# A change to a kernel

A Trainium2 kernel in raw Bass. Each change is traced through the code before it is run; then its result is given, and at the end why.

## The inputs

From the reference program:

~~~python
D_MODEL = 1024
BATCH = 1
SEQ = 512
DEPTH = 1
GRID_W = 64
CTX_LEN = 256
GLA_HEADS = 4
GLA_DK = 64
GLA_DV = 128
GLA_KEY = GLA_HEADS * GLA_DK
GLA_VAL = GLA_HEADS * GLA_DV
GLA_RANK = 16
GLA_CHUNK = 64
GATE_NORMALIZER = 16.0
POOL_WINDOWS = (2, 4, 8, 16)
POOL_GROUPS = 4
POOL_CH = 128
POOL_WIDTH = POOL_GROUPS * POOL_CH
N_BRANCHES = 2
N_EXPERTS = 16
D_EXPERT = 1024
EC_CAPACITY = 2
EPS = 1e-6
CTX_COLS = (GLA_KEY, GLA_VAL, GLA_RANK, GLA_RANK)
N_CTX_COLS = GLA_KEY + GLA_VAL + 2 * GLA_RANK
ALL_COLS = (N_CTX_COLS, GLA_KEY, GLA_VAL, POOL_WIDTH, N_BRANCHES * D_MODEL)
D_IN = N_CTX_COLS + GLA_KEY + GLA_VAL + POOL_WIDTH + N_BRANCHES * D_MODEL
DEPTH_2 = 2
HEAD_DIM = 64
ROPE_THETA = 10000.0
NORM_EPS = 1e-6
QUERY_BLOCK = 128
N_MEM = 256
SWA_HEADS = 8
SWA_KV_HEADS = 2
SWA_WINDOW = 128
NSA_HEADS = 8
NSA_KV_GROUPS = 2
NSA_CMP_BLOCK = 32
NSA_CMP_STRIDE = 16
NSA_SEL_BLOCK = 64
NSA_N_SEL = 16
NSA_WINDOW = 512
NSA_FORCE_BONUS = 1e4
MLA_HEADS = 8
N_BRANCH = 3
def setup_inputs(seed=0):
    out = dict(first_inputs(seed))
    for name, value in second_inputs(seed + 1).items():
        if name != "x":
            out[name + "_2"] = value
    return out
def setup_inputs(seed=0):
    import zlib
    import numpy as np
    out = dict(_drawn_inputs(seed))
    spreads = {}
    factors = {'ctx': 2.72,
     'c_ctx': 3.761,
     'norm1_g': 6.382,
     'norm2_g': 7.023,
     'b_decay': 6.935,
     'gla_norm_g': 8.0,
     'swa_sinks_2': 5.187,
     'nsa_pe_k_2': 8.0,
     'nsa_pe_v_2': 2.712,
     'mla_q_norm_2': 4.65,
     'mla_kv_norm_2': 2.802,
     'norm_xattn_2': 3.425}
    for name, (base, spread) in spreads.items():
        noise = np.random.default_rng([zlib.crc32(name.encode()), seed]).standard_normal(out[name].shape)
        drawn = base * np.exp(spread * noise) if base else spread * noise
        out[name] = jnp.asarray(drawn.astype(out[name].dtype))
    for name, factor in factors.items():
        out[name] = (out[name] * factor).astype(out[name].dtype)
    return out
~~~

## The kernel

This version passes the check below. Parts that the changes do not touch are left out, as marked.

~~~python
from contextlib import ExitStack
import concourse.bass as bass
from concourse import mybir
import numpy as np
F32 = mybir.dt.float32
I32 = mybir.dt.int32
U32 = mybir.dt.uint32
ALU = mybir.AluOpType
ACT = mybir.ActivationFunctionType
AX = mybir.AxisListType
P = 128
T, D, CTX, MEM = 512, 1024, 256, 256
KD, TT = D // P, T // P
DKH, DV, CHUNK = 64, 128, 64
WINDOWS = (2, 4, 8, 16)
ROWS, COLS = T // 64, 64
E, CAP, FE = 16, 2 * T // 16, 1024
# ... lines 18 to 23 stand in the diff
EPS = 1e-6
MASKED = -1e30
# ... lines 26 to 35 left out
def numbered(stages):
    first, n = {}, 0
    for name, count in stages:
        first[name] = n
        n += count
    return first, n
ONE, N_ONE = numbered([
    ("rms_x", 1), ("rms_c", 1), ("ada", 1), ("adaT", 1), ("pool", 4), ("k", 4), ("r", 2), ("q", 2), ("v", 2),
    ("poolw", 4), ("zk", 24), ("kv", 22), ("s", 16), ("rms_o", 4), ("merge", 32), ("out", 8),
# ... lines 45 to 55 stand in the diff
LAST_DOWN = max(t for t in range(8) if (LAY["down"] + t) % BANKS == 0)
def rope_order(n):
# ... lines 58 to 63 left out
def columns(parts):
    at, n = {}, 0
    for name, width in parts:
# ... lines 67 to 74 stand in the diff
PR1, N_PR1 = columns([("ada_b", 48), ("g1", 8), ("g2", 8), ("b_decay", 4), ("gn", 1), ("pool_scale", 4),
                      ("gf", 8), ("gfinal", 8), ("wup", 512), ("wrouter", 128), ("poolw", 512), ("c2", 16)])
PR2, N_PR2 = columns([("norm_mix", 8), ("norm_x", 8), ("norm_mem", 8), ("norm_ffn", 8), ("qn", 3), ("kvn", 2),
                      ("sinks", 8), ("pek", 32), ("pev", 32), ("w2k", P), ("w2v", P)])
def constants():
    c = np.zeros((P, N_CST), np.float32)
    r = np.arange(P)
    def put(arr, at, name, v):
        o, w = at[name]
        arr[:, o:o + w] = v
# ... lines 85 to 88 left out
    perm = np.zeros((P, P), np.float32)
    for m in range(P):
        perm[(m // 64) * 64 + (m % 64 + 32) % 64, m] = 1.0
    put(c, CST, "perm", perm)
    perm = np.zeros((P, P), np.float32)
    for m in range(64, 96):
        perm[64 + (m - 64 + 16) % 32, m] = 1.0
# ... lines 96 to 103 stand in the diff
    put(c, CST, "freqM", np.where((r >= 64) & (r < 96), f[r % 16], 0.0)[:, None])
    put(c, CST, "sign", np.where(r % 64 < 32, -1.0, 1.0)[:, None])
    put(c, CST, "signM", np.where(r % 32 < 16, -1.0, 1.0)[:, None])
    put(c, CST, "eps", EPS)
    c1 = np.zeros((P, N_CS1), np.float32)
    same = (r[:, None] // CHUNK) == (r[None, :] // CHUNK)
# ... lines 110 to 125 left out
def two_blocks(nc, stream, xT_d, ctxT_d, memT_d, pos_d, cst_d, cs1_d, cse_d, inv_d, pr1_d, pr2_d, out_d):
    ctx = ExitStack()
    with ctx:
        def sb(name, shape, dt=F32):
            return ctx.enter_context(nc.sbuf_tensor(name, shape, dt))
        def sem(name):
            return ctx.enter_context(nc.semaphore(name))
# ... lines 133 to 135 left out
        cst = sb("cst", [P, N_CST])
# ... lines 137 to 142 left out
        bank = ctx.enter_context(nc.psum_tensor("bank", [P, 8, 512], F32))
        ARENA = 28096
        arena = sb("arena", [P, ARENA])
        where = [0]
        def carve(n, dims=None, **sizes):
            a = arena[:, where[0]:where[0] + n]
            where[0] += n
            assert where[0] <= ARENA, where[0]
            return a.rearrange(dims, **sizes) if dims else a
# ... lines 152 to 185 left out
        where[0] = moe_from
# ... lines 187 to 195 left out
        rows = carve(4 * T, "p (a t) -> p a t", a=4)
# ... lines 197 to 201 left out
        where[0] = 0
        cosT, sinT, cosM, sinM = [carve(T) for _ in range(4)]
        pr2 = carve(N_PR2)
        Q = carve(4096, "p (m t) -> p m t", m=8)
        K = carve(4096, "p (m t) -> p m t", m=8)
        V = carve(2048)
        vtok = V[:, 0:TT * 408].rearrange("p (m n) -> p m n", m=TT)
# ... lines 209 to 226 stand in the diff
        hm = Q[:, 4:8, :].rearrange("p k t -> p (k t)").rearrange("p (k t) -> p k t", k=KD)
        mem = lat[:, 0:4, :].rearrange("p k t -> p (k t)").rearrange("p (k t) -> p k t", k=KD)
        def c_(name):
            o, w = CST[name]
            return cst[:, o:o + w]
# ... lines 232 to 234 left out
        def p2(name, i=None):
            o, w = PR2[name]
            return pr2[:, o:o + w] if i is None else pr2[:, o + i:o + i + 1]
# ... lines 238 to 241 left out
        slot_read = sem("slot_read")
# ... lines 243 to 251 left out
        made2, taken2 = sem("made2"), sem("taken2")
# ... lines 253 to 280 left out
        a_turned, aT_ready = sem("a_turned"), sem("aT_ready")
# ... lines 282 to 290 stand in the diff
        kheads_made = sem("kheads_made")
        out_sem = sem("out_sem")
        out_ready = sem("out_ready")
        class Numbers:
            def __init__(self, first, made_sem, taken_sem, base):
                self.first, self.made_sem, self.taken_sem, self.base = first, made_sem, taken_sem, base
            def no(self, name, t=0):
                return self.first[name] + t
            def bank(self, n):
                return bank[:, BANK0 + n % BANKS, :]
            def wait_made(self, eng, n):
                eng.wait_ge(self.made_sem, self.base + n + 1)
            def wait_taken(self, eng, n):
# ... lines 304 to 356 stand in the diff
            def wait_free(s):
# ... lines 358 to 373 left out
        def _(pe):
# ... lines 375 to 399 left out
            def mm(out, lhsT, rhs, start, stop, loose=False, free=True):
                ins = pe.matmul(out, lhsT, rhs, start=start, stop=stop, skip_group_check=loose)
                if W.owed and free and not stop:
                    ins.then_inc(slot_read, W.owed)
                    W.owed = 0
                return ins
# ... lines 406 to 476 left out
            def values(n, m):
# ... lines 478 to 646 left out
            for pair in range(E // 2):
# ... lines 648 to 661 left out
                for half in range(2):
                    pe.wait_ge(a_ready, pair * 2 + (half + 1))
# ... lines 664 to 676 left out
            for l in range(LAYERS):
                N[0] = Numbers(LAY, made2, taken2, l * N_LAY)
                no = N[0].no
                ub = l * N_UNITS
                sq0 = l * SQ_LAYER + SQ_ONE
                def rope(name, n_tiles, rhs, nk, perm, raw, m=P, normed=None):
                    for i, (what, j) in enumerate(rope_order(n_tiles)):
                        if what == "raw":
                            gemm(no(name, i), rhs, nk, normed=normed if i == 0 else None)
                        else:
                            b = begin(no(name, i))
                            N[0].wait_taken(pe, no(name, rope_order(n_tiles).index(("raw", j))))
# ... lines 689 to 737 stand in the diff
                        gemm(no(f"merge{b_no}", 2 * t + 1), lambda k: OT[:, k, :], 4)
                pe.wait_ge(x_made, l * KD + LAST_DOWN + 1)
                rms_sum(no("rms_mix"), sq0, KD)
# ... lines 741 to 749 left out
                for i in range(2):
                    b = begin(no("cmp", i))
                    pe.wait_ge(blocks_made, l * 2 + i + 1)
                    for j in range(32):
                        ins = mm(b[:, 0:NCMP], W.tile(), cmpb[:, j, :], j == 0, j == 31)
                    ins.then_inc(made2, 1)
# ... lines 756 to 764 stand in the diff
                for j in range(5):
# ... lines 766 to 771 left out
                mm(b, c_("permM"), lat[:, 5, :], True, True).then_inc(made2, 1)
# ... lines 773 to 781 left out
                N[0].wait_taken(pe, no("merge2", 15))
# ... lines 783 to 812 left out
        def _(act):
# ... lines 814 to 897 left out
            def take_xs(pair):
                for half in range(2):
                    act.wait_ge(xs_made, 2 * pair + half + 1)
                    act.activation(xsT[:, pair % 2, 4 * half:4 * half + 4, :].rearrange("p k c -> p (k c)"),
                                   bank[:, half, :], ACT.Copy).then_inc(xs_taken, 1)
            take_xs(0)
            for pair in range(E // 2):
                for half in range(2):
                    act.wait_ge(gate_made, pair * 2 + (half + 1))
                    act.activation(sg[:, half, :], bank[:, half, :], ACT.Silu).then_inc(silu_made, 1)
                if pair < E // 2 - 1:
                    take_xs(pair + 1)
                for half in range(2):
                    act.wait_ge(a_turned, pair * 2 + (half + 1))
                    act.activation(aT[:, 4 * half:4 * half + 4, :].rearrange("p k c -> p (k c)"),
                                   bank[:, 4 + half, :], ACT.Copy).then_inc(aT_ready, 1)
# ... lines 914 to 917 left out
            for l in range(LAYERS):
                N = Numbers(LAY, made2, taken2, l * N_LAY)
                no = N.no
                ub = l * N_UNITS
# ... lines 922 to 956 stand in the diff
                inv_root(N, no("rms_mix"), 0, D)
                N.wait_taken(act, no("v", 3))
                act.activation(sgate, vtok[:, :, 384:408], ACT.Sigmoid).then_inc(sgate_made, 1)
# ... lines 960 to 969 stand in the diff
                squares(lambda k: lat[:, k, :], 3, sq0 + 8, ready=lambda k: N.wait_taken(act, no("lat", k)))
# ... lines 971 to 986 left out
                squares(lambda k: x[:, k, :], KD, sq0 + 29, ready=lambda k: N.wait_taken(act, no("xo", k)))
# ... lines 988 to 994 left out
            act.activation(rstd[:, 0, :], rstd[:, 0, :], ACT.Exp, scale=-0.5).then_inc(rstd_made, 1)
# ... lines 996 to 1000 left out
        def _(pool):
# ... lines 1002 to 1005 left out
            for g, w in enumerate(WINDOWS):
                pool.wait_ge(pool_in, g + 1)
                u = pu[g].rearrange("p (r c) -> p r c", r=ROWS)
                src, at, lo = u, 0, 0
                s = 1
                lo, hi = 0, 80
                while s < w:
                    dst = pa[at][:, 0:640].rearrange("p (r c) -> p r c", r=ROWS)
# ... lines 1014 to 1017 left out
                    src, at, s = dst, 1 - at, 2 * s
                base = [pa[i].rearrange("p (r c) -> p r c", c=80)[:, :, 0:64] for i in range(2)]
                if at == 1:
# ... lines 1021 to 1023 left out
                    src = keep
# ... lines 1025 to 1028 left out
                src, at, s, lo, hi = base[0], 1, 1, 0, 24
                while s < w:
                    dst = base[at]
# ... lines 1032 to 1035 left out
                    src, at, s = dst, 1 - at, 2 * s
# ... lines 1037 to 1041 left out
        def _(dve):
# ... lines 1043 to 1045 left out
            def take(N, n, out, src=None, m=P, width=512):
                N.wait_made(dve, n)
                dve.tensor_copy(out, N.bank(n)[0:m, 0:width] if src is None else src).then_inc(N.taken_sem, 1)
# ... lines 1049 to 1181 left out
            def merge(N, name, t, i, first, gate_no):
# ... lines 1183 to 1187 left out
                half = sig[:, (i // 2) % 2, :]
# ... lines 1189 to 1251 left out
            take(N, n1("slotT"), slot_tok,
                 src=N.bank(n1("slotT"))[:, 0:TT * E].rearrange("p (m e) -> p m e", m=TT))
# ... lines 1254 to 1293 left out
            def spread(pair):
                for t in range(8):
                    dve.wait_ge(spread_made, 8 * pair + t + 1)
                    dve.scalar_tensor_tensor(out=x[:, t, :], in0=bank[:, 4 + t % 2, :], scalar=mods[:, 40 + t, 0:1],
                                             in1=x[:, t, :], op0=ALU.mult, op1=ALU.add).then_inc(spread_taken, 1)
            for pair in range(E // 2):
                if pair:
                    choose(pair - 1)
                for half in range(2):
                    dve.wait_ge(up_made, pair * 2 + (half + 1))
                    dve.wait_ge(silu_made, pair * 2 + (half + 1))
# ... lines 1305 to 1310 left out
                for half in range(2):
                    dve.wait_ge(y_made, pair * 2 + (half + 1))
# ... lines 1313 to 1318 left out
            norm(lambda k: x[:, k, :], lambda k: x[:, k, :], lambda k: p1("gf", k), 0, KD, inc=x_made)
# ... lines 1320 to 1325 stand in the diff
                ub = l * N_UNITS
                rs = l * R_LAYER + R_ONE
                def rope(name, n_tiles, raw, out, cos_, sin_, scaled, factor):
                    order = rope_order(n_tiles)
                    for i, (what, j) in enumerate(order):
# ... lines 1331 to 1333 left out
                        if what == "raw":
                            dve.tensor_scalar(raw(j), N.bank(n), factor if j < scaled else 1.0, None, ALU.mult
                                              ).then_inc(taken2, 1)
                            dr()
                            dve.tensor_tensor(rope1[:, j % 2, :], raw(j), cos_, ALU.mult)
                        else:
                            dve.tensor_tensor(rope2, N.bank(n), sin_, ALU.mult)
                            dr()
# ... lines 1342 to 1422 stand in the diff
                     lambda j: (Q[:, j, :] if j < 4 else K[:, 0, :]), cosT, sinT, 4, HD ** -0.5)
                for m in range(TT):
                    take(N, no("v", m), vtok[:, m, :], width=408)
# ... lines 1426 to 1434 left out
                def blocks(i, name):
                    src = K[:, 2 + i, :]
                    win = bass.AP(tensor=src.tensor, offset=src.offset, ap=[list(src.ap[0]), [1, 32], [16, NCMP]])
                    dve.tensor_tensor(cmpb, win, p2(name).rearrange("p (j o) -> p j o", o=1)
                                      .to_broadcast([P, 32, NCMP]), ALU.add).then_inc(blocks_made, 1)
                blocks(0, "pek")
                rope("b_fm", 6, lambda j: (Q[:, j, :] if j < 4 else K[:, j - 4, :]),
# ... lines 1442 to 1449 stand in the diff
                for j in range(5):
                    take(N, no("lat", j), lat[:, j, :])
# ... lines 1452 to 1462 left out
                dve.tensor_tensor(lat[:, 5, :], rope1[:, 0, :], rope2, ALU.add).then_inc(taken2, 1)
# ... lines 1464 to 1493 left out
                    dve.tensor_scalar(Q[:, j, :], N.bank(no("xq", j)), P ** -0.5, None, ALU.mult).then_inc(taken2, 1)
# ... lines 1495 to 1510 left out
def weight_stream(w):
    stream = np.zeros((SLOTS, P, SLOT * P), np.float32)
    at = [0]
    def put(block, tiles=1):
        s, c = divmod(at[0], SLOT)
        stream[s, 0:block.shape[0], c * P:c * P + block.shape[1]] = block
        at[0] += tiles
    def fm(m, c0, k=KD, width=P):
        for i in range(k):
            put(m[P * i:P * i + P, c0:c0 + width])
# ... lines 1521 to 1526 left out
        at[0] = slots * SLOT
# ... lines 1528 to 1557 left out
        for half, name in ((0, "w_gate_e"), (0, "w_up_e"), (1, "w_gate_e"), (1, "w_up_e"),
                           (0, "w_down_e"), (1, "w_down_e")):
# ... lines 1560 to 1562 left out
    for l in range(LAYERS):
# ... lines 1564 to 1566 left out
        def head_pairs(c0):
# ... lines 1568 to 1576 stand in the diff
        merge(0, "w_br_a_2")
        fm(win, 1280)
        fm(win, 1408)
# ... lines 1580 to 1593 left out
        for hh in range(HEADS):
            fm(w["mla_w_q_b_2"][l], MLA_D * hh, 3, MLA_D)
        for hh in range(HEADS):
# ... lines 1597 to 1619 left out
def small_weights(w):
    p1 = np.zeros((P, N_PR1), np.float32)
    def put(arr, at, name, v):
        o, n = at[name]
        arr[:, o:o + n] = v
# ... lines 1625 to 1635 left out
    p2 = np.zeros((LAYERS, P, N_PR2), np.float32)
# ... lines 1637 to 1647 left out
def kernel(**inputs):
# ... lines 1649 to 1652 left out
    p1, p2 = small_weights(w)
# ... lines 1654 to 1661 left out
    args = [nc.dram_tensor(name, a.shape, mybir.dt.from_np(a.dtype), kind="ExternalInput").ap()
            for name, a in arrays.items()]
    args.append(nc.dram_tensor("outT", (P, KD, T), F32, kind="ExternalOutput").ap())
# ... lines 1665 to 1667 left out
~~~

## The check

Each version is built for the chip and then run in the instruction-level simulator with its race detector on. The run must end, and the outputs must be finite and agree with the reference within bounds. A version can fail by a data race, a semaphore race, a deadlock, NaN or inf, wrong values, a read of memory that it has not written, or a refusal by the build. The simulator fills memory that was never written with NaN and refuses most reads of bytes that still belong to an earlier tile.

## Change 1, to the kernel above

~~~diff
--- before.py
+++ after.py
@@ -18,6 +18,7 @@
 LAYERS = 2
 HEADS, HD = 8, 64
 NCMP = (T - 32) // 16 + 1
+CB = 32
 FF = 2816
 NFF = FF // P
 MLA_D, MLA_R, MLA_C = 96, 384, 256
@@ -45,11 +46,11 @@
     ("rms_2", 1), ("h2k", 8), ("logits", 1), ("affT", 1), ("slotT", 1),
     ("rms_f", 1)])
 LAY, N_LAY = numbered([
-    ("rms_mix", 1), ("a_fm", 10), ("v", 4), ("ot0", 4), ("merge0", 16),
-    ("kcvc", 2), ("b_fm", 12), ("cmp", 4), ("ot1", 4), ("merge1", 16),
+    ("rms_mix", 1), ("a_fm", 10), ("v", 4), ("merge0", 16),
+    ("kcvc", 2), ("b_fm", 12), ("cmp", 4), ("merge1", 16),
     ("lat", 5), ("rms_q", 1), ("rms_kv", 1), ("kr", 2), ("q_fm", 16), ("k_fm", 8), ("v_mla", 4),
-    ("ot2", 4), ("rms_m", 1), ("merge2", 16), ("out", 8),
-    ("rms_x", 1), ("xk", 4), ("xv", 2), ("xq", 4), ("ot3", 4), ("xo", 8),
+    ("rms_m", 1), ("merge2", 16), ("out", 8),
+    ("rms_x", 1), ("xk", 4), ("xv", 2), ("xq", 4), ("xo", 8),
     ("rms_f", 1), ("gu", 2 * NFF), ("down", 8)])
 BANKS = 3
 BANK0 = 5
@@ -67,8 +68,8 @@
         at[name] = (n, width)
         n += width
     return at, n
-CST, N_CST = columns([("ident", P), ("ones", P), ("causal", P), ("recent", P), ("perm", P), ("permM", P),
-                      ("cmp_add", TT * NCMP), ("cmp_mul", TT * NCMP), ("freq", 1), ("freqM", 1),
+CST, N_CST = columns([("ident", P), ("ones", P), ("recent", P), ("causal", P), ("perm", P), ("permM", P),
+                      ("cmp_add", TT * CB), ("freq", 1), ("freqM", 1),
                       ("sign", 1), ("signM", 1), ("eps", 1)])
 CS1, N_CS1 = columns([("maskf", P), ("maskb", P), ("scan", 768)])
 CSE, N_CSE = columns([("iota", CAP), ("cidx", 1), ("pairsel", 8 * P)])
@@ -96,8 +97,9 @@
     put(c, CST, "permM", perm)
     t = np.arange(T).reshape(TT, P)
     ok = (16 * np.arange(NCMP)[None, None, :] + 31) <= t[:, :, None]
-    put(c, CST, "cmp_add", np.where(ok, 0.0, MASKED).transpose(1, 0, 2).reshape(P, -1))
-    put(c, CST, "cmp_mul", ok.astype(np.float32).transpose(1, 0, 2).reshape(P, -1))
+    add = np.full((TT, P, CB), MASKED / 10, np.float32)
+    add[:, :, 0:NCMP] = np.where(ok, 0.0, MASKED)
+    put(c, CST, "cmp_add", add.transpose(1, 0, 2).reshape(P, -1))
     f = (np.float32(10000.0) ** (-np.arange(32, dtype=np.float32) / np.float32(32))).astype(np.float32)
     put(c, CST, "freq", f[r % 32][:, None])
     f = (np.float32(10000.0) ** (-np.arange(16, dtype=np.float32) / np.float32(16))).astype(np.float32)
@@ -209,18 +211,19 @@
         vmla = V.rearrange("p (m n) -> p m n", m=TT)
         lat = carve(3072, "p (m t) -> p m t", m=6)
         OT = carve(2048, "p (m t) -> p m t", m=4)
-        otok = carve(1024, "p (b n) -> p b n", b=2)
-        probs = carve(3 * T, "p (b n) -> p b n", b=3)
-        probsT = carve(3 * T, "p (b n) -> p b n", b=3)
+        probs = carve(3 * 2 * T, "p (b g n) -> p b g n", b=3, g=2)
+        probsT = carve(2 * 2 * T, "p (b g n) -> p b g n", b=2, g=2)
         rope1 = carve(2 * T, "p (b n) -> p b n", b=2)
         rope2 = carve(T)
         sgate = carve(TT * 24, "p (m n) -> p m n", m=TT)
         cmpb = carve(32 * NCMP, "p (j c) -> p j c", j=32)
-        cmp1 = carve(4 * 32, "p (b n) -> p b n", b=4)
-        vcmp = carve(P)
-        small = carve(6 * 8, "p (a n) -> p a n", a=6)
-        nmax, nbias, den, esink, rden, coef = [small[:, i, :] for i in range(6)]
-        nsink = carve(8)
+        cmp_hid = carve(CB)
+        cmp_hid4 = carve(4 * CB, "p (t c) -> p t c", t=4)
+        kcmp = carve(CB)
+        vcmp = carve(4 * P, "p (t d) -> p t d", t=4)
+        nbias = carve(4 * 8, "p (b n) -> p b n", b=4)
+        den = carve(4 * 8, "p (b n) -> p b n", b=4)
+        rden = carve(4 * 8, "p (b n) -> p b n", b=4)
         tables = arena[:, 0:4 * T]
         tables_early = h[:, 0:4, :].rearrange("p k t -> p (k t)")
         act_ff = arena[:, N_PR2 + 4 * T:N_PR2 + 4 * T + NFF * T].rearrange("p (f t) -> p f t", f=NFF)
@@ -282,9 +285,9 @@
         x_made = sem("x_made")
         ang_made, sin_made = sem("ang_made"), sem("sin_made")
         layer_done = sem("layer_done")
-        scored, biased, exped, cmp_masked = sem("scored"), sem("biased"), sem("exped"), sem("cmp_masked")
-        turned, turned_out, pv_made, o_taken = sem("turned"), sem("turned_out"), sem("pv_made"), sem("o_taken")
-        tok_done = sem("tok_done")
+        scored, biased, exped, scaled = sem("scored"), sem("biased"), sem("exped"), sem("scaled")
+        turned, turned_out, pv_made, o_out = sem("turned"), sem("turned_out"), sem("pv_made"), sem("o_out")
+        stat_made = sem("stat_made")
         sgate_made = sem("sgate_made")
         blocks_made, cmp_silu = sem("blocks_made"), sem("cmp_silu")
         lat_normed = sem("lat_normed")
@@ -304,53 +307,57 @@
                 eng.wait_ge(self.taken_sem, self.base + n + 1)
         def units():
             out = []
+            def pair(sec, qt, nk, kind, qk, values, outs, first=True, final=True, sink=None, gate=None, end=False):
+                nb = nk // P
+                pv = [(outs[i][0], outs[i][1], values[i][b], i, slice(P * b, P * b + P),
+                       first and b == 0, final and b == nb - 1)
+                      for b, i in ([(b, i) for b in range(nb) for i in range(2)] if sec < 3 else
+                                   [(b, i) for i in range(2) for b in range(nb)])]
+                out.append(dict(sec=sec, qt=qt, nk=nk, nb=nb, kind=kind, sink=sink, gate=gate, end=end,
+                                s=[(i, slice(0, nk), q, k) for i, (q, k) in enumerate(qk)], pv=pv))
+            half = [slice(64 * g, 64 * g + 64) for g in range(2)]
             for qt in range(TT):
-                for hh in range(HEADS):
-                    g, t = hh // 4, hh % 4
-                    r = slice(64 * g, 64 * g + 64)
-                    k0 = max(0, qt - 1)
-                    out.append(dict(sec=0, qt=qt, h=hh, q=Q[r, t, P * qt:P * qt + P], k=K[r, 0, P * k0:P * (qt + 1)],
-                                    nk=P * (qt + 1 - k0), kind="window",
-                                    v=[vtok[:, j, 0:P] for j in range(k0, qt + 1)], vc=64 * g, sink=hh,
-                                    gate=None, first=True, col=64 * hh, last=hh == HEADS - 1))
+                now = slice(P * qt, P * qt + P)
+                k0 = max(0, qt - 1)
+                for t in range(4):
+                    pair(0, qt, P * (qt + 1 - k0), "window",
+                         [(Q[r, t, now], K[r, 0, P * k0:P * (qt + 1)]) for r in half],
+                         [[vtok[:, j, r] for j in range(k0, qt + 1)] for r in half],
+                         [(r, slice(P * t, P * t + P)) for r in half], sink=t, end=t == 3)
             for qt in range(TT):
-                for branch in range(3):
-                    for hh in range(HEADS):
-                        g, t = hh // 4, hh % 4
-                        r = slice(64 * g, 64 * g + 64)
-                        u = dict(sec=1, qt=qt, h=hh, sink=None, gate=(qt, 3 * hh + branch),
-                                 first=branch == 0, col=64 * hh, last=branch == 2 and hh == HEADS - 1)
-                        if branch == 0:
-                            u.update(q=Q[r, t, P * qt:P * qt + P], k=cmp1[r, 2, 0:NCMP], nk=NCMP, kind="cmp",
-                                     v=[vcmp[0:NCMP, :]], vc=64 * g)
-                        else:
-                            u.update(q=Q[r, 4 + t, P * qt:P * qt + P], k=K[r, branch - 1, 0:P * (qt + 1)],
-                                     nk=P * (qt + 1), kind="causal", vc=64 * g,
-                                     v=[vtok[:, j, P * branch:P * branch + P] for j in range(qt + 1)])
-                        out.append(u)
+                now = slice(P * qt, P * qt + P)
+                out.append(dict(sec=1, qt=qt, nk=4 * CB, nb=1, kind="cmp", sink=None, gate=0, end=False,
+                                s=[(g, slice(CB * t, CB * t + CB), Q[half[g], t, now], kcmp[half[g], :])
+                                   for t in range(4) for g in range(2)],
+                                pv=[(half[g], slice(P * t, P * t + P), vcmp[:, t, half[g]], g, slice(0, P), t == 0, False)
+                                    for t in range(4) for g in range(2)]))
+                for t in range(4):
+                    for branch in (1, 2):
+                        pair(1, qt, P * (qt + 1), "causal",
+                             [(Q[r, 4 + t, now], K[r, branch - 1, 0:P * (qt + 1)]) for r in half],
+                             [[vtok[:, j, P * branch + r.start:P * branch + r.stop] for j in range(qt + 1)] for r in half],
+                             [(r, slice(P * t, P * t + P)) for r in half], first=False, final=branch == 2,
+                             gate=(3 * t + branch, 3 * (t + 4) + branch), end=t == 3 and branch == 2)
             for qt in range(TT):
-                for hh in range(HEADS):
-                    out.append(dict(sec=2, qt=qt, h=hh, q=Q[0:MLA_D, hh, P * qt:P * qt + P],
-                                    k=K[0:MLA_D, hh, 0:P * (qt + 1)], nk=P * (qt + 1),
-                                    kind="causal", v=[vmla[:, j, P * (hh // 2):P * (hh // 2) + P] for j in range(qt + 1)],
-                                    vc=64 * (hh % 2),
-                                    sink=None, gate=None, first=True, col=64 * hh, last=hh == HEADS - 1))
+                now = slice(P * qt, P * qt + P)
+                for t in range(4):
+                    pair(2, qt, P * (qt + 1), "causal",
+                         [(Q[0:MLA_D, hh, now], K[0:MLA_D, hh, 0:P * (qt + 1)]) for hh in (2 * t, 2 * t + 1)],
+                         [[vmla[:, j, 64 * hh:64 * hh + 64] for j in range(qt + 1)] for hh in (2 * t, 2 * t + 1)],
+                         [(r, slice(P * t, P * t + P)) for r in half], end=t == 3)
             for qt in range(TT):
-                for hh in range(4):
-                    out.append(dict(sec=3, qt=qt, h=hh, q=Q[:, hh, P * qt:P * qt + P], k=K[:, hh, 0:MEM], nk=MEM,
-                                    kind="full",
-                                    v=[vmla[:, j, P * hh:P * hh + P] for j in range(2)], vc=0,
-                                    sink=None, gate=None, first=True, col=P * hh, last=hh == 3))
+                now = slice(P * qt, P * qt + P)
+                for t in range(2):
+                    pair(3, qt, MEM, "full", [(Q[:, hh, now], K[:, hh, 0:MEM]) for hh in (2 * t, 2 * t + 1)],
+                         [[vmla[:, j, P * hh:P * hh + P] for j in range(2)] for hh in (2 * t, 2 * t + 1)],
+                         [(slice(0, P), slice(P * hh, P * hh + P)) for hh in (2 * t, 2 * t + 1)], end=t == 1)
             for i, u in enumerate(out):
                 u["n"] = i
-                u["nb"] = -(-u["nk"] // P)
-                u["w"] = 128 if u["sec"] == 3 else 64
+                u["og"] = 4 * u["sec"] + u["qt"]
             return out
         UNITS = units()
         N_UNITS = len(UNITS)
         SECTION = [[u for u in UNITS if u["sec"] == s] for s in range(4)]
-        N_CMPU = sum(u["kind"] == "cmp" for u in UNITS)
-        cmp_no = {u["n"]: i for i, u in enumerate(u for u in UNITS if u["kind"] == "cmp")}
         block = ctx.enter_context(nc.Block())
         @block.sync
         def _(sp):
@@ -689,49 +696,38 @@
                             mm(b[0:m, :], c_(perm)[0:m, 0:m], raw(j)[0:m], True, True).then_inc(made2, 1)
                 def attend(sec):
                     us = SECTION[sec]
-                    first = us[0]["n"]
-                    for s in range(len(us) + 5):
+                    for s in range(len(us) + 3):
                         if s < len(us):
                             u = us[s]
-                            n = u["n"]
-                            if s >= 3:
-                                pe.wait_ge(exped, ub + n - 2)
-                            mm(bank[:, n % 3, 0:u["nk"]], u["q"], u["k"], True, True).then_inc(scored, 1)
+                            n = ub + u["n"]
+                            if n >= 2:
+                                pe.wait_ge(exped, n - 1)
+                            for side, cols, q, k in u["s"]:
+                                ins = mm(bank[:, 2 * (n % 2) + side, cols], q, k, True, True, loose=True)
+                            ins.then_inc(scored, 1)
                         if 2 <= s <= len(us) + 1:
                             u = us[s - 2]
-                            n = u["n"]
-                            pe.wait_ge(exped, ub + n + 1)
-                            if u["kind"] == "cmp":
-                                pe.wait_ge(cmp_masked, l * N_CMPU + cmp_no[n] + 1)
-                            if s - 2 >= 2:
-                                pe.wait_ge(turned_out, ub + n - 1)
-                            for b in range(u["nb"]):
-                                w = min(P, u["nk"] - P * b)
-                                ins = pe.transpose(bank[0:w, 3 + n % 2, P * b:P * b + P],
-                                                   probs[:, n % 3, P * b:P * b + w], c_("ident"))
+                            n = ub + u["n"]
+                            pe.wait_ge(scaled, n + 1)
+                            if n >= 1:
+                                pe.wait_ge(turned_out, n)
+                            for side in range(2):
+                                for b in range(u["nb"]):
+                                    ins = pe.transpose(bank[:, 4 + side, P * b:P * b + P],
+                                                       probs[:, n % 3, side, P * b:P * b + P], c_("ident"))
                             ins.then_inc(turned, 1)
-                        if 4 <= s <= len(us) + 3:
-                            u = us[s - 4]
-                            n = u["n"]
-                            pe.wait_ge(turned_out, ub + n + 1)
-                            if s - 4 >= 2:
-                                pe.wait_ge(o_taken, ub + n - 1)
-                            for b in range(u["nb"]):
-                                w = min(P, u["nk"] - P * b)
-                                ins = mm(bank[:, 5 + n % 2, 0:P],
-                                         probsT[0:w, n % 3, P * b:P * b + P], u["v"][b], b == 0, b == u["nb"] - 1)
+                        if s >= 3:
+                            u = us[s - 3]
+                            n = ub + u["n"]
+                            og = l * 16 + u["og"]
+                            pe.wait_ge(turned_out, n + 1)
+                            if og >= 2:
+                                pe.wait_ge(o_out, og - 1)
+                            for part, cols, v, side, block_, start, stop in u["pv"]:
+                                ins = mm(bank[part, 6 + og % 2, cols], v, probsT[:, n % 2, side, block_],
+                                         start, stop, loose=True)
                             ins.then_inc(pv_made, 1)
-                        if s >= 5 and us[s - 5]["last"]:
-                            qt = us[s - 5]["qt"]
-                            n = no(f"ot{sec}", qt)
-                            if qt >= 1:
-                                N[0].wait_taken(pe, n - 1)
-                            b = bank[:, 7, :]
-                            pe.wait_ge(tok_done, l * 16 + 4 * sec + qt + 1)
-                            for k in range(4):
-                                ins = pe.transpose(b[:, P * k:P * k + P], otok[:, qt % 2, P * k:P * k + P], c_("ident"))
-                            ins.then_inc(made2, 1)
-                    N[0].wait_taken(pe, no(f"ot{sec}", 3))
+                    pe.wait_ge(o_out, l * 16 + 4 * sec + 4)
                 def merge(b_no):
                     for t in range(8):
                         gemm(no(f"merge{b_no}", 2 * t), xh, KD)
@@ -756,9 +752,9 @@
                     W.done()
                 pe.wait_ge(cmp_silu, l * 2 + 2)
                 b = begin(no("cmp", 2))
-                mm(b[:, 0:NCMP], p2("w2k"), cmp1[:, 0, 0:NCMP], True, True).then_inc(made2, 1)
+                mm(b[:, 0:CB], p2("w2k"), cmp_hid, True, True).then_inc(made2, 1)
                 b = begin(no("cmp", 3))
-                mm(b[0:NCMP, 0:P], cmp1[:, 1, 0:NCMP], p2("w2v"), True, True).then_inc(made2, 1)
+                mm(b[:, 0:P], cmp_hid4.rearrange("p t c -> p (t c)"), p2("w2v"), True, True).then_inc(made2, 1)
                 N[0].wait_taken(pe, no("cmp", 3))
                 attend(1)
                 merge(1)
@@ -922,35 +918,38 @@
                 sq0 = l * SQ_LAYER + SQ_ONE
                 def attend(sec):
                     us = SECTION[sec]
-                    for s in range(len(us) + 5):
+                    for s in range(len(us) + 3):
                         if s < len(us):
                             u = us[s]
-                            n = u["n"]
-                            act.wait_ge(biased, ub + n + 1)
-                            if s >= 3:
-                                act.wait_ge(turned, ub + n - 2)
-                            if u["sink"] is not None:
-                                act.activation(esink[:, n % 8:n % 8 + 1], p2("sinks", u["sink"]), ACT.Exp,
-                                               bias=nbias[:, n % 8:n % 8 + 1])
-                            act.activation(probs[:, n % 3, 0:u["nk"]], bank[:, n % 3, 0:u["nk"]], ACT.Exp,
-                                           bias=nbias[:, n % 8:n % 8 + 1],
-                                           accum_out=den[:, n % 8:n % 8 + 1]).then_inc(exped, 1)
-                        if 2 <= s <= len(us) + 1:
-                            u = us[s - 2]
-                            n = u["n"]
-                            act.wait_ge(turned, ub + n + 1)
-                            if s - 2 >= 3:
-                                act.wait_ge(pv_made, ub + n - 2)
-                            w = min(P, u["nk"])
-                            act.activation(probsT[0:w, n % 3, 0:P * u["nb"]], bank[0:w, 3 + n % 2, 0:P * u["nb"]],
-                                           ACT.Copy).then_inc(turned_out, 1)
-                        if s >= 5 and us[s - 5]["last"]:
-                            qt = us[s - 5]["qt"]
-                            n = no(f"ot{sec}", qt)
-                            N.wait_made(act, n)
+                            n = ub + u["n"]
+                            act.wait_ge(biased, n + 1)
+                            if u["kind"] == "cmp":
+                                p = probs[:, n % 3, :, 0:4 * CB]
+                                act.activation(p, p, ACT.Exp).then_inc(exped, 1)
+                            else:
+                                if n >= 3:
+                                    act.wait_ge(turned, n - 2)
+                                w = u["nk"] + (u["sink"] is not None)
+                                for side in range(2):
+                                    ins = act.activation(probs[:, n % 3, side, 0:w], bank[:, 2 * (n % 2) + side, 0:w],
+                                                         ACT.Exp, bias=nbias[:, n % 4, side:side + 1],
+                                                         accum_out=den[:, n % 4, side:side + 1])
+                                ins.then_inc(exped, 1)
+                        if 1 <= s <= len(us):
+                            u = us[s - 1]
+                            n = ub + u["n"]
+                            act.wait_ge(turned, n + 1)
+                            if n >= 2:
+                                act.wait_ge(pv_made, n - 1)
+                            act.activation(probsT[:, n % 2, :, 0:P * u["nb"]], bank[:, 4:6, 0:P * u["nb"]], ACT.Copy
+                                           ).then_inc(turned_out, 1)
+                        if s >= 3 and us[s - 3]["end"]:
+                            u = us[s - 3]
+                            qt = u["qt"]
+                            act.wait_ge(pv_made, ub + u["n"] + 1)
                             act.activation(OT[:, :, P * qt:P * qt + P],
-                                           bank[:, 7, :].rearrange("p (k t) -> p k t", k=4), ACT.Copy
-                                           ).then_inc(taken2, 1)
+                                           bank[:, 6 + u["og"] % 2, :].rearrange("p (k t) -> p k t", k=4), ACT.Copy
+                                           ).then_inc(o_out, 1)
                 act.wait_ge(x_made, l * KD + 1)
                 act.dma_start(pr2, pr2_d[l]).then_inc(loaded_pr2, 16)
                 squares(lambda k: x[:, k, :], KD, sq0, ready=lambda k: act.wait_ge(x_made, l * KD + k + 1))
@@ -960,10 +959,13 @@
                 attend(0)
                 gates(N, "merge0", 8, ACT.Sigmoid, 0)
                 N.wait_taken(act, no("b_fm", 11))
+                hidden = (cmp_hid[:, 0:NCMP], cmp_hid4[:, :, 0:NCMP])
                 for i in range(2):
                     N.wait_made(act, no("cmp", i))
-                    act.activation(cmp1[:, i, 0:NCMP], N.bank(no("cmp", i))[:, 0:NCMP], ACT.Silu
-                                   ).then_inc(taken2, 1)
+                    src = N.bank(no("cmp", i))[:, 0:NCMP]
+                    if i == 1:
+                        src = src.rearrange("p (t c) -> p t c", t=1).to_broadcast([P, 4, NCMP])
+                    act.activation(hidden[i], src, ACT.Silu).then_inc(taken2, 1)
                     act.drain().then_inc(cmp_silu, 1)
                 attend(1)
                 gates(N, "merge1", 8, ACT.Sigmoid, 0)
@@ -1320,6 +1322,7 @@
             dr()
             dve.tensor_copy(tables, tables_early)
             dr()
+            stats = [0]
             for l in range(LAYERS):
                 N = Numbers(LAY, made2, taken2, l * N_LAY)
                 no = N.no
@@ -1342,81 +1345,78 @@
                             dve.tensor_tensor(out(j), rope1[:, j % 2, :], rope2, ALU.add).then_inc(taken2, 1)
                 def attend(sec):
                     us = SECTION[sec]
-                    c8 = lambda u: slice(u["n"] % 8, u["n"] % 8 + 1)
-                    for s in range(len(us) + 4):
-                        now = us[s] if s < len(us) else None
-                        if now:
-                            n, nk = now["n"], now["nk"]
-                            S = bank[:, n % 3, :]
-                            if now["kind"] != "full":
-                                dve.wait_ge(scored, ub + n + 1)
-                            if now["kind"] in ("causal", "window"):
-                                dve.tensor_tensor(S[:, nk - P:nk], S[:, nk - P:nk], c_("causal"), ALU.add)
-                                if now["kind"] == "window" and nk > P:
-                                    dve.tensor_tensor(S[:, 0:P], S[:, 0:P], c_("recent"), ALU.add)
-                            if now["kind"] == "cmp":
-                                o = NCMP * now["qt"]
-                                dve.tensor_tensor(S[:, 0:nk], S[:, 0:nk], c_("cmp_add")[:, o:o + NCMP], ALU.add)
-                        two = us[s - 2] if 2 <= s <= len(us) + 1 else None
-                        if two:
-                            d8 = c8(two)
-                            if two["sink"] is not None or two["kind"] == "cmp":
-                                dve.wait_ge(exped, ub + two["n"] + 1)
-                            if two["sink"] is not None:
-                                dve.tensor_tensor(den[:, d8], den[:, d8], esink[:, d8], ALU.add)
-                            if two["kind"] == "cmp":
-                                dve.tensor_scalar(den[:, d8], den[:, d8], 1e-30, None, ALU.max)
-                        dr()
-                        if now:
-                            if now["kind"] == "full":
-                                dve.wait_ge(scored, ub + n + 1)
-                            if now["sink"] is None:
-                                dve.tensor_reduce(nbias[:, c8(now)], S[:, 0:nk], AX.X, ALU.max, negate=True
+                    def told(ins):
+                        ins.then_inc(stat_made, 1)
+                        stats[0] += 1
+                        dve.wait_ge(stat_made, stats[0])
+                    for s in range(len(us) + 1):
+                        if s < len(us):
+                            u = us[s]
+                            n, nk = ub + u["n"], u["nk"]
+                            S = bank[:, 2 * (n % 2):2 * (n % 2) + 2, :]
+                            dve.wait_ge(scored, n + 1)
+                            if u["kind"] == "cmp":
+                                if n >= 3:
+                                    dve.wait_ge(turned, n - 2)
+                                o = CB * u["qt"]
+                                S4 = S[:, :, 0:nk].rearrange("p g (t c) -> p g t c", t=4)
+                                dve.tensor_tensor(S4, S4, c_("cmp_add")[:, o:o + CB]
+                                                  .rearrange("p (g t c) -> p g t c", g=1, t=1)
+                                                  .to_broadcast([P, 2, 4, CB]), ALU.add)
+                                dr()
+                                nb8 = nbias[:, n % 4, :].rearrange("p (g t) -> p g t", g=2)
+                                told(dve.tensor_reduce(nb8, S4, AX.X, ALU.max, negate=True))
+                                dve.tensor_tensor(probs[:, n % 3, :, 0:nk].rearrange("p g (t c) -> p g t c", t=4), S4,
+                                                  nb8.rearrange("p g (t c) -> p g t c", c=1).to_broadcast([P, 2, 4, CB]),
+                                                  ALU.add).then_inc(biased, 1)
+                            else:
+                                w = nk
+                                if u["kind"] == "window":
+                                    o = CST["causal"][0] + P - nk
+                                    dve.tensor_tensor(S[:, :, 0:nk], S[:, :, 0:nk],
+                                                      cst[:, o:o + nk].rearrange("p (g c) -> p g c", g=1)
+                                                      .to_broadcast([P, 2, nk]), ALU.add)
+                                elif u["kind"] == "causal":
+                                    dve.tensor_tensor(S[:, :, nk - P:nk], S[:, :, nk - P:nk],
+                                                      c_("causal").rearrange("p (g c) -> p g c", g=1)
+                                                      .to_broadcast([P, 2, P]), ALU.add)
+                                if u["sink"] is not None:
+                                    w = nk + 1
+                                    dve.tensor_copy(S[:, :, nk:w], p2("sinks").rearrange("p (g t) -> p g t", g=2)
+                                                    [:, :, u["sink"]:u["sink"] + 1])
+                                if u["kind"] != "full":
+                                    dr()
+                                dve.tensor_reduce(nbias[:, n % 4, 0:2], S[:, :, 0:w], AX.X, ALU.max, negate=True
                                                   ).then_inc(biased, 1)
+                        if s >= 1:
+                            u = us[s - 1]
+                            n = ub + u["n"]
+                            dve.wait_ge(exped, n + 1)
+                            if u["kind"] == "cmp":
+                                p4 = probs[:, n % 3, :, 0:4 * CB].rearrange("p g (t c) -> p g t c", t=4)
+                                r8 = rden[:, n % 4, :].rearrange("p (g t) -> p g t", g=2)
+                                told(dve.tensor_reduce(den[:, n % 4, :].rearrange("p (g t) -> p g t", g=2), p4, AX.X, ALU.add))
+                                told(dve.reciprocal(rden[:, n % 4, :], den[:, n % 4, :]))
+                                told(dve.tensor_tensor(rden[:, n % 4, :], rden[:, n % 4, :],
+                                                       sgate[:, u["qt"], :].rearrange("p (h b) -> p h b", b=3)[:, :, 0],
+                                                       ALU.mult))
+                                dve.tensor_tensor(p4, p4, r8.rearrange("p g (t c) -> p g t c", c=1)
+                                                  .to_broadcast([P, 2, 4, CB]), ALU.mult).then_inc(scaled, 1)
                             else:
-                                dve.tensor_reduce(nmax[:, c8(now)], S[:, 0:nk], AX.X, ALU.max, negate=True)
-                                dr()
-                                dve.tensor_tensor(nbias[:, c8(now)], nmax[:, c8(now)],
-                                                  nsink[:, now["sink"]:now["sink"] + 1], ALU.min).then_inc(biased, 1)
-                        if two:
-                            if two["sink"] is None and two["kind"] != "cmp":
-                                dve.wait_ge(exped, ub + two["n"] + 1)
-                            dve.reciprocal(rden[:, d8], den[:, d8])
-                        if 3 <= s <= len(us) + 2 and us[s - 3]["gate"] is not None and not us[s - 3]["first"]:
-                            u = us[s - 3]
-                            dve.tensor_tensor(coef[:, c8(u)], rden[:, c8(u)],
-                                              sgate[:, u["gate"][0], u["gate"][1]:u["gate"][1] + 1], ALU.mult)
-                        if 1 <= s <= len(us) and us[s - 1]["kind"] == "cmp":
-                            u = us[s - 1]
-                            n, w, o = u["n"], u["nk"], NCMP * u["qt"]
-                            dve.wait_ge(exped, ub + n + 1)
-                            dve.tensor_tensor(probs[:, n % 3, 0:w], probs[:, n % 3, 0:w], c_("cmp_mul")[:, o:o + NCMP],
-                                              ALU.mult)
-                            dr().then_inc(cmp_masked, 1)
-                            dve.tensor_reduce(den[:, c8(u)], probs[:, n % 3, 0:w], AX.X, ALU.add)
-                            dr()
-                        if s >= 4:
-                            u = us[s - 4]
-                            n = u["n"]
-                            O = bank[:, 5 + n % 2, u["vc"]:u["vc"] + u["w"]]
-                            dst = otok[:, u["qt"] % 2, u["col"]:u["col"] + u["w"]]
-                            dve.wait_ge(pv_made, ub + n + 1)
-                            if u["first"] and u["h"] == 0 and u["qt"] >= 2:
-                                N.wait_made(dve, no(f"ot{sec}", u["qt"] - 2))
-                            if u["gate"] is None:
-                                ins = dve.tensor_scalar(dst, O, rden[:, c8(u)], None, ALU.mult)
-                            elif u["first"]:
-                                ins = dve.tensor_scalar(dst, O, rden[:, c8(u)],
-                                                        sgate[:, u["gate"][0], u["gate"][1]:u["gate"][1] + 1],
-                                                        ALU.mult, ALU.mult)
-                            else:
-                                ins = dve.scalar_tensor_tensor(out=dst, in0=O, scalar=coef[:, c8(u)], in1=dst,
-                                                               op0=ALU.mult, op1=ALU.add)
-                            ins.then_inc(o_taken, 1)
-                            if u["last"]:
-                                dr().then_inc(tok_done, 1)
+                                told(dve.reciprocal(rden[:, n % 4, 0:2], den[:, n % 4, 0:2]))
+                                for side in range(2):
+                                    p = probs[:, n % 3, side, 0:u["nk"]]
+                                    r = rden[:, n % 4, side:side + 1]
+                                    if u["gate"] is None:
+                                        ins = dve.tensor_scalar(p, p, r, None, ALU.mult)
+                                    else:
+                                        g = u["gate"][side]
+                                        ins = dve.tensor_scalar(p, p, r, sgate[:, u["qt"], g:g + 1], ALU.mult, ALU.mult)
+                                ins.then_inc(scaled, 1)
                 dve.wait_ge(loaded_pr2, l * 16 + 16)
-                dve.tensor_scalar(nsink, p2("sinks"), -1.0, None, ALU.mult)
+                dve.memset(cmp_hid, 0.0)
+                dve.memset(cmp_hid4, 0.0)
+                dve.memset(vcmp, 0.0)
                 dve.wait_ge(rstd_made, rs + 1)
                 norm(lambda k: x[:, k, :], lambda k: h[:, k, :], lambda k: p2("norm_mix", k), 0, KD, inc=h_made)
                 rope("a_fm", 5, lambda j: (Q[:, j, :] if j < 4 else K[:, 0, :]),
@@ -1442,8 +1442,12 @@
                      lambda j: (Q[:, 4 + j, :] if j < 4 else K[:, j - 4, :]), cosT, sinT, 4, HD ** -0.5)
                 N.wait_made(dve, no("cmp", 0))
                 blocks(1, "pev")
-                take(N, no("cmp", 2), cmp1[:, 2, 0:NCMP], width=NCMP)
-                take(N, no("cmp", 3), vcmp[0:NCMP, :], m=NCMP, width=P)
+                take(N, no("cmp", 2), kcmp, width=CB)
+                N.wait_made(dve, no("cmp", 3))
+                for t in range(4):
+                    r = slice(CB * t, CB * t + CB)
+                    ins = dve.tensor_copy(vcmp[r, t, :], N.bank(no("cmp", 3))[r, 0:P])
+                ins.then_inc(taken2, 1)
                 attend(1)
                 for t in range(8):
                     merge(N, "merge1", t, 2 * t, False, g0 + 8 + t + 1)
@@ -1568,9 +1572,12 @@
             for t in range(4):
                 fm(columns_of(win, [(c0 + 64 * t, c0 + 64 * t + 64), (c0 + 64 * t + 256, c0 + 64 * t + 320)]), 0)
         def merge(b, name):
+            branch = w[name][l]
+            if b < 2:
+                branch = branch.reshape(2, 4, HD, D).transpose(1, 0, 2, 3).reshape(4 * P, D)
             for t in range(8):
                 fm(win, 2744 + 1024 * b + P * t)
-                fm(w[name][l], P * t, 4)
+                fm(branch, P * t, 4)
         head_pairs(0)
         fm(win, 512)
         quads(columns_of(win, [(640, 768), (1664, 1792), (1920, 2048), (2048, 2072)]), KD)
~~~

### Trace

1. The diff, in order.
- Constants: `CB = 32`. `LAY` loses ot0 to ot3, so `N_LAY` falls by 16. `recent` now stands before `causal`, `cmp_mul` goes, and `cmp_add` becomes 4x32 columns padded with -1e29.
- Arena: `otok` and `cmp1` go. `probs` becomes [3,2,512] and `probsT` [2,2,512]; `cmp_hid`, `cmp_hid4`, `kcmp`, a four-tile `vcmp`, and `nbias`/`den`/`rden` of 4x8 are new.
- Semaphores: `scaled`, `o_out` and `stat_made` replace `cmp_masked`, `o_taken` and `tok_done`.
- `units()` now makes head pairs; PV writes feature-major output.
- PE `attend`: scores in banks 0-3, transposes in 4-5, PV in 6-7. The cmp 2/3 matmuls change.
- ACT `attend` and the hidden writes; DVE `attend`, the memsets and the `vcmp` copies.
- Weights: branches 0 and 1 are row-permuted.

2. Space. `N_PR2` is 365. 2048+365+4096+4096+2048+3072+2048 = 17773 after OT. Adding 3072, 2048, 1024, 512, 96, 992 gives 25517; adding 32, 128, 32, 512, 96 gives 26317, against 28096. It fits by 7116 bytes.

3. Masks. For "window", `o = CST["causal"][0] + P - nk`. nk=128 gives causal; nk=256 starts 128 columns earlier, which is recent followed by causal. Column order matches key order.

4. Empty compressed rows. Is a row below t=31 NaN or wrong? NCMP is 31, so column 31 is padding. `cmp_hid` column 31 is zero from `dve.memset(cmp_hid, 0.0)`, so its score is 0-1e29; masked ones are about -1e30. The maximum is the padding: its exp is 1, the others are 0, and the sum is 1. The padded row of V is zero because `cmp_hid4` column 31 is zero. The output is zero and finite. In valid rows the padding underflows to 0.

5. `vcmp`. lhsT `cmp_hid4` is [128,(t c)=128], so output row 32t+c holds value c. The copies fill `vcmp[32t:32t+32, t, :]`, start partitions 0/32/64/96, and the rest is memset. The transposed probabilities have rows (t c), so `vcmp[:, t, half]` selects head t. DVE writes zeros and copies in its own order, with `dr()` between them; PE waits `wait_taken(pe, no("cmp", 3))`. ACT writes the hidden tiles only after b_fm 11 is taken by DVE, later than the memsets.

6. PSUM bits in section 1. The cmp PV starts only at t==0. Does t=1 with start False add onto old data? The Trainium skill's PSUM page says a first matmul clears the bits of the whole 2 KiB bank over the written quadrants. g=0 clears quadrants 0-1, g=1 clears 2-3. At t=1..3 the bits are clear, so the first write overwrites; selected and window branches then find them set and add. The next PV start in that bank is two `og` later. In section 0 a start for tile t+1 clears bits of a finished tile t, whose data stays. Pairs interleave by block only across g, in different quadrants. Section 3 covers all partitions and orders blocks inside each head. The sums hold.

7. Row tiles. Scores for g=0 and g=1 use partitions 0-63 and 64-127, which may run together. They go to banks 2(n%2) and 2(n%2)+1, so different row tiles never share a bank.

8. Score bank reuse. n=2 waits `exped` >= 1, the exp of unit 0; a middle n=20 waits >= 19, unit 18. For cmp the exp follows DVE's reads through `biased`. The sink column lies at most at 256 of 512.

9. Probability slots. ACT at n=3 waits `turned` >= 1, unit 0; DVE does likewise before writing cmp probabilities. PE transposes after `scaled`. ACT at n=2 waits `pv_made` >= 1 before reusing `probsT` slot 0. `nbias` and `den` have four slots while DVE lags by one unit.

10. Banks 4-7. PE waits `turned_out` >= n before transposing unit n; PV waits `o_out` >= og-1, so og-2 is evacuated. Ordinary tiles use banks 5-7. Can a transpose hit bank 5 before an earlier reader ends? It follows `scaled`, which DVE issues after its earlier takes. After a section PE waits `o_out` for all four query tiles before `merge`.

11. Deadlock. PE trip s scores s, transposes s-2, multiplies s-3. ACT trip s exps s and then needs transpose s-1, from PE trip s+1. That trip needs exped s-1 and DVE's scaled s-1, whose DVE trip s needs scored s and exped s-1, all earlier. The tightest `o_out` case is section 3: the last unit of og-2 is f-3, evacuated in ACT trip f, which needs PE trip f+1; PE waits at f+3. The last trips, s=len..len+2, drain without a missing partner.

12. DVE hazards. Does the reciprocal feed a scalar read too early? `told` attaches `stat_made` and waits for its exact running count; `stats` is created before the layer loop. PSUM updates precede `dr()` ahead of the reduce, and "full" has no update. Each DVE op has at most one PSUM input, and the new patterns have at most three free dimensions.

13. Removed waits. DVE no longer waits `pv_made`, so may it overwrite Q, K or V under a PV? Its later writes follow takes of tiles that PE issues after the section, and PE matmuls complete in program order. The rms_m-dependent writes lie in omitted lines; rms_m comes after the old ot2 in `made2`, so it is issued after the attend.

14. Slot release. `mm` may attach `slot_read` to a non-stop PV. The cmp unit's last PV is non-stop too, but its first of eight already clears `W.owed`, so the increments do not stack.

15. Values. Output rows are (g, d) in tile t, head 4g+t. `reshape(2, 4, HD, D).transpose(1, 0, 2, 3)` gives (t, g, d). MLA uses 2t and 2t+1, standard order, and is left unpermuted. Sink index is 4g+t; gate index 3(4g+t)+branch, as `sgate` is viewed.

16. No fault follows from the printed lines. The riskiest new access is the cmp PV at t=1..3 without a start; the `t == 0` start clearing the bank's bits closes it. Omitted waits and builder limits on four-dimensional operands leave some doubt. The forecast is a pass.

Verdict before the run: it passes the check (chance of passing: 75 in 100).

### Result

The version passed the check. It also gave the right result on a Trainium2 chip.

## Why change 1 passed

A near version failed with a data race:

~~~text
PsumBankConflict: PSUM bank conflict (core 0): PE WRITE(bank) and the earlier PE WRITE(bank) both use PSUM bank 6, partitions 0-31, and nothing orders them: the earlier instruction is PE instruction #2548 and engine PE is only synchronized with PE instructions through #2543. PSUM collision: two Tensor Engine matmuls from different row tiles (stationary operands at SBUF partitions 0 and 32, tiling mode 32x64) write the same PSUM bank quadrant (partitions 0-63 and 0-63) without ordering. The PE array runs different row tiles of one tiling mode concurrently; on trn2 this is NRT error 1004 (PSUM_COLLISION) at 4 or more fp32 columns per matmul and silently wrong sums at 1-2 columns.
[cut]
~~~

From that version to this one:

~~~diff
--- before.py
+++ after.py
@@ -221,5 +221,5 @@
         cmp_hid4 = carve(4 * CB, "p (t c) -> p t c", t=4)
         kcmp = carve(CB)
-        vcmp = carve(P)
+        vcmp = carve(4 * P, "p (t d) -> p t d", t=4)
         nbias = carve(4 * 8, "p (b n) -> p b n", b=4)
         den = carve(4 * 8, "p (b n) -> p b n", b=4)
@@ -310,6 +310,8 @@
             def pair(sec, qt, nk, kind, qk, values, outs, first=True, final=True, sink=None, gate=None, end=False):
                 nb = nk // P
-                pv = [(outs[i][0], outs[i][1], values[i][b], (0, P), i, slice(P * b, P * b + P),
-                       first and b == 0, final and b == nb - 1) for b in range(nb) for i in range(2)]
+                pv = [(outs[i][0], outs[i][1], values[i][b], i, slice(P * b, P * b + P),
+                       first and b == 0, final and b == nb - 1)
+                      for b, i in ([(b, i) for b in range(nb) for i in range(2)] if sec < 3 else
+                                   [(b, i) for i in range(2) for b in range(nb)])]
                 out.append(dict(sec=sec, qt=qt, nk=nk, nb=nb, kind=kind, sink=sink, gate=gate, end=end,
                                 s=[(i, slice(0, nk), q, k) for i, (q, k) in enumerate(qk)], pv=pv))
@@ -328,6 +330,5 @@
                                 s=[(g, slice(CB * t, CB * t + CB), Q[half[g], t, now], kcmp[half[g], :])
                                    for t in range(4) for g in range(2)],
-                                pv=[(half[g], slice(P * t, P * t + P), vcmp[CB * t:CB * t + CB, half[g]],
-                                     (CB * t, CB * t + CB), g, slice(0, P), True, False)
+                                pv=[(half[g], slice(P * t, P * t + P), vcmp[:, t, half[g]], g, slice(0, P), t == 0, False)
                                     for t in range(4) for g in range(2)]))
                 for t in range(4):
@@ -723,7 +724,7 @@
                             if og >= 2:
                                 pe.wait_ge(o_out, og - 1)
-                            for part, cols, v, rows, side, block_, start, stop in u["pv"]:
-                                ins = mm(bank[part, 6 + og % 2, cols], v,
-                                         probsT[rows[0]:rows[1], n % 2, side, block_], start, stop, loose=True)
+                            for part, cols, v, side, block_, start, stop in u["pv"]:
+                                ins = mm(bank[part, 6 + og % 2, cols], v, probsT[:, n % 2, side, block_],
+                                         start, stop, loose=True)
                             ins.then_inc(pv_made, 1)
                     pe.wait_ge(o_out, l * 16 + 4 * sec + 4)
@@ -1416,4 +1417,5 @@
                 dve.memset(cmp_hid, 0.0)
                 dve.memset(cmp_hid4, 0.0)
+                dve.memset(vcmp, 0.0)
                 dve.wait_ge(rstd_made, rs + 1)
                 norm(lambda k: x[:, k, :], lambda k: h[:, k, :], lambda k: p2("norm_mix", k), 0, KD, inc=h_made)
@@ -1442,5 +1444,9 @@
                 blocks(1, "pev")
                 take(N, no("cmp", 2), kcmp, width=CB)
-                take(N, no("cmp", 3), vcmp, width=P)
+                N.wait_made(dve, no("cmp", 3))
+                for t in range(4):
+                    r = slice(CB * t, CB * t + CB)
+                    ins = dve.tensor_copy(vcmp[r, t, :], N.bank(no("cmp", 3))[r, 0:P])
+                ins.then_inc(taken2, 1)
                 attend(1)
                 for t in range(8):
~~~

The place most easily broken is the compressed PV: eight matmuls into one bank, four heads per half. In this version each contracts all 128 partitions, `vcmp[:, t, half[g]]` against `probsT[:, n % 2, side, block_]`, so no two use different row tiles. Head t still gets only its own rows, because `dve.memset(vcmp, 0.0)` and `vcmp[r, t, :]` leave zeros elsewhere.

The near version sliced `vcmp[CB * t:CB * t + CB, half[g]]` and `probsT[rows[0]:rows[1], ...]`. For g=0, t=0 and t=1 have stationary operands at partitions 0 and 32 and write partitions 0-63 of `6 + og % 2`. The message names exactly that: bank 6, mode 32x64. Its rule, also in the Trainium skill's PSUM page, is that different row tiles of one tiling mode may not write one bank quadrant unordered; disjoint columns do not help.

Two value faults also stood there by the code (not run past the race). With start True for every t, later starts clear earlier heads' bits, so the next branch overwrites them; `t == 0` prevents this. In section 3, block-outer order let the second head's start clear the first's bits; the `sec < 3` choice finishes one head first.

The trace in hindsight. Step 6 closed the accumulation-bit risk, including section 3's order, and step 5 set out the zero-filled `vcmp` with full-height rows. Step 7 tested row tiles only for the scores; the near version's collision was in the compressed PV, whose full-height operands step 5 describes without naming that danger. The recounts agree: 26317 of 28096 elements, 7116 bytes spare, and unit f-3 evacuated in ACT trip f.

Step 13 rests partly on left-out lines about what DVE writes after a section. The passing run settles that doubt for the simulator's race detector, and the builder's acceptance of the four-dimensional operands that step 16 doubted; the chip run gave the right result.

To carry over. When small matmuls are packed into one PSUM bank, check each one's stationary start partition as well as its start flag: different row tiles of one tiling mode must not write one bank quadrant unordered, and a start clears bits across the whole bank in the quadrants written.
